# A change to a kernel

A Trainium2 kernel in raw Bass. Each change is traced through the code before it is run; then its result is given, and at the end why.

## The inputs

From the reference program:

~~~python
D_MODEL = 1024
BATCH = 1
SEQ = 256
DEPTH = 2
MLA_HEADS = 16
MLA_Q_RANK = 384
MLA_KV_RANK = 256
MLA_NOPE = 64
MLA_ROPE = 32
MLA_QK = MLA_NOPE + MLA_ROPE
MLA_V = 64
ROPE_THETA = 10000.0
Q_BLOCK = 128
GLA_HEADS = 4
GLA_DK = D_MODEL // 2 // GLA_HEADS
GLA_DV = D_MODEL // GLA_HEADS
GLA_GATE_RANK = 16
GLA_TAU = 16.0
GLA_CHUNK = 64
PEER_HEADS = 8
PEER_NKEYS = 128
PEER_EXPERTS = PEER_NKEYS * PEER_NKEYS
PEER_QDIM = 128
PEER_HALF = PEER_QDIM // 2
PEER_TOPK = 16
PEER_BLOCK = 128
NORM_EPS = 1e-6
N_MLA = (DEPTH + 1) // 2
N_GLA = DEPTH // 2
DEPTH_2 = 1
HEAD_DIM = 64
GRID_W = 64
NA_HEADS = 8
NA_KH_MAX = 8
NA_KW = 16
NA_QCB = NA_KW
NA_SPAN = 2 * NA_KW
SW_HEADS = 8
SW_KV_HEADS = 2
SW_WINDOW = 128
SW_BLOCK = 128
T5_BUCKETS = 32
T5_MAX_DIST = 128
FFN_HIDDEN = -(-8 * D_MODEL // (3 * 256)) * 256
A_W = NA_HEADS * HEAD_DIM
B_QW = SW_HEADS * HEAD_DIM
B_KVW = SW_KV_HEADS * HEAD_DIM
IN_WIDTHS = [A_W, A_W, A_W, B_QW, B_KVW, B_KVW, D_MODEL, D_MODEL]
def setup_inputs(seed=0):
    out = dict(first_inputs(seed))
    for name, value in second_inputs(seed + 1).items():
        if name != "x":
            out[name + "_2"] = value
    return out
def setup_inputs(seed=0):
    import zlib
    import numpy as np
    out = dict(_drawn_inputs(seed))
    spreads = {}
    factors = {'mla_g_q_lat': 4.129,
     'mla_g_kv_lat': 3.557,
     'mla_g_qn': 4.443,
     'mla_g_kn': 4.407,
     'gla_b_g': 7.463,
     'gla_g_on': 4.278,
     'norm_mix_2': 5.561,
     'q_norm_a_2': 8.0,
     'k_norm_a_2': 8.0,
     'rpb_a_2': 6.506,
     'q_norm_b_2': 8.0,
     'k_norm_b_2': 8.0,
     'sink_b_2': 8.0,
     't5_table_2': 8.0,
     'norm_ffn_2': 8.0}
    for name, (base, spread) in spreads.items():
        noise = np.random.default_rng([zlib.crc32(name.encode()), seed]).standard_normal(out[name].shape)
        drawn = base * np.exp(spread * noise) if base else spread * noise
        out[name] = __import__('jax').numpy.asarray(drawn.astype(out[name].dtype))
    for name, factor in factors.items():
        out[name] = (out[name] * factor).astype(out[name].dtype)
    return out
~~~

## The kernel

This version passes the check below. Parts that the changes do not touch are left out, as marked.

~~~python
import math
from contextlib import ExitStack
import numpy as np
import concourse.bass as bass
from concourse import mybir
ALU = mybir.AluOpType
ACT = mybir.ActivationFunctionType
AX_X = mybir.AxisListType.X
F32 = mybir.dt.float32
F32R = mybir.dt.float32r
F16 = mybir.dt.float16
I32 = mybir.dt.int32
U32 = mybir.dt.uint32
P = 128
D = 1024
KD = D // P
T = 256
NT = T // P
# ... lines 19 to 24 left out
H_G, DK_G, DV_G, R_G, TAU, CH = 4, 128, 256, 16, 16.0, 64
# ... lines 26 to 28 left out
H_P, NK, TOPK = 8, 128, 16
SLOTS = H_P * TOPK
GATE_UP = 2.0 ** 14
# ... lines 32 to 52 left out
class Signal:
    def __init__(self, sem):
        self.sem, self.base = sem, 0
    def at(self, n):
        return n + self.base
    def advance(self, n):
        self.base += n
    def claim(self, n):
        part = Signal(self.sem)
        part.base = self.base
# ... lines 63 to 66 left out
        self.sem, self.count = sem, 0
# ... lines 68 to 71 left out
RAW, RING = 4, 3
SKEW, SLOT = 16, 1088
AHEAD = RAW + 1
class Kernel:
    def __init__(self, nc, ctx, dram):
        self.nc, self.ctx, self.dram = nc, ctx, dram
        self.signals, self.named = {}, {}
        self.bank = [ctx.enter_context(nc.psum_tensor(f"bank{i}", [P, 512], F32)) for i in range(8)]
# ... lines 80 to 82 left out
        self.ident = self.sb(ctx, "ident", [P, P])
        self.cols = self.sb(ctx, "cols", [P, N_COLS])
        self.rows = self.sb(ctx, "rows", [P, N_ROWS])
# ... lines 86 to 89 left out
        self.hi = self.sb(ctx, "hi", [P, RING, SLOT], F32R)
        self.lo = self.sb(ctx, "lo", [P, RING, SLOT], F32R)
        self.kept = self.sb(ctx, "kept", [P, KD, T])
        self.part = self.sb(ctx, "part", [P, NT, 2])
# ... lines 94 to 98 left out
        self.hi_done, self.lo_dve, self.lo_pool, self.eaten = (
            ctx.enter_context(nc.semaphore(x)) for x in ("hi_done", "lo_dve", "lo_pool", "eaten"))
        self.slabs, self.lo_at, self.lows = [], [], {self.lo_dve: 0, self.lo_pool: 0}
    def sb(self, ctx, name, shape, dt=F32):
        self.named[name] = self.named.get(name, 0) + 1
        return ctx.enter_context(self.nc.sbuf_tensor(f"{name}_{self.named[name]}", shape, dt))
    def sig(self, name):
        if name not in self.signals:
            self.signals[name] = Signal(self.ctx.enter_context(self.nc.semaphore(name)))
        return self.signals[name]
    def col(self, name):
        a, n = COLS[name]
        return self.cols[:, a:a + n]
    def row(self, name):
        a, n = ROWS[name]
        return self.rows[:, a:a + n]
def add_slab(k, src, x, e, low, skew=(0, 0)):
    k.lows[low] += 1
    k.slabs.append((src, x, e, skew))
    k.lo_at.append((low, k.lows[low]))
def weight_stream(k):
# ... lines 120 to 132 left out
    for l in range(2):
        w = k.dram[f"w_query{l}"]
        for c in range(2):
            for b in range(4):
                add_slab(k, rows_of(w, 2 * b, 2, c * 512, 512), 2, 512, k.lo_dve, (SKEW, SKEW))
# ... lines 138 to 144 stand in the diff
                if c0 == G_LOW:
                    add_slab(k, rows_of(w, 0, KD, c0, R_G), KD, R_G, k.lo_dve)
                else:
                    for b in range(4):
# ... lines 149 to 177 left out
def load_slab(k, sp, n):
    if n >= len(k.slabs):
        return
    if n >= RAW:
        low, value = k.lo_at[n - RAW]
# ... lines 183 to 187 left out
def split_hi(k, act, n):
# ... lines 189 to 194 left out
    act.activation(k.hi[:, n % RING, at_hi:at_hi + x * e], k.raw[:, n % RAW, 0:x * e], ACT.Copy).then_inc(k.hi_done, 1)
def split_lo(k, eng, n):
# ... lines 197 to 200 left out
    eng.tensor_tensor(k.lo[:, n % RING, at_lo:at_lo + x * e], k.raw[:, n % RAW, 0:x * e],
                      k.hi[:, n % RING, at_hi:at_hi + x * e].bitcast(F32), ALU.subtract).then_inc(k.lo_at[n][0], 1)
# ... lines 203 to 206 left out
class Norm:
    def __init__(self, k, gain, raw, row, given=False):
        self.k, self.gain, self.given = k, k.col(gain), given
        self.raw, self.row = [k.bank[i] for i in raw], k.bank[row][:, 0:T]
        self.added = k.sig("no_added").claim(0 if given else 4)
        self.squared = k.sig("no_squared").claim(3 if given else 4)
        self.summed = k.sig("no_summed").claim(1 if given else 0)
        self.meaned, self.rooted = (k.sig(f"no_{x}").claim(1) for x in ("meaned", "rooted"))
        self.raised = k.sig("no_raised").claim(KD // 2)
        self.kept_dve, self.kept_act = (k.sig(f"no_{x}").claim(KD // 4) for x in ("kept_dve", "kept_act"))
        self.spread = k.sig("no_spread").claim(1)
        self.whole, self.hi = (k.sig(f"no_{x}").claim(KD) for x in ("whole", "hi"))
        self.lo = k.sig("no_lo").claim(KD)
    def given_square(self, act, junk, a, c):
        k, half = self.k, slice(c * 512, (c + 1) * 512)
        act.activation(junk[:, a, half], k.h[:, a, half], ACT.Square, scale=D ** -0.5,
                       accum_out=k.part[:, a, c:c + 1]).then_inc(self.squared.sem, 1)
    def given_sum(self, dve, junk):
        k, half = self.k, slice(0, 512)
        dve.tensor_tensor_reduce(out=junk[:, 1, half], in0=k.h[:, 1, half], in1=k.h[:, 1, half], scale=1.0 / D, scalar=0.0,
                                 op0=ALU.mult, op1=ALU.add, accum_out=k.part[:, 1, 0:1]).then_inc(self.summed.sem, 1)
    def given_raise(self, pe, a):
        for c in range(KD):
            last = pe.transpose(self.raw[c // 2][:, c % 2 * T + a * P:c % 2 * T + (a + 1) * P],
# ... lines 231 to 239 stand in the diff
        act.activation(ps, k.h[:, a, c * 512:(c + 1) * 512], ACT.Square, scale=D ** -0.5,
                       accum_out=k.part[:, a, c:c + 1]).then_inc(self.squared.sem, 1)
    def raise_all(self, pe):
        for n in range(KD // 2):
            if n % 2 == 0:
                pe.wait_ge(self.added.sem, self.added.at(n + 2))
# ... lines 246 to 249 left out
            last.then_inc(self.raised.sem, 1)
    def mean(self, dve):
        k = self.k
        dve.wait_ge(self.squared.sem, self.squared.at(3 if self.given else 4))
        if self.given:
            dve.wait_ge(self.summed.sem, self.summed.at(1))
        dve.scalar_tensor_tensor(out=k.mean[:], in0=k.part[:, :, 0], scalar=EPS, in1=k.part[:, :, 1], op0=ALU.add,
                                 op1=ALU.add).then_inc(self.meaned.sem, 1)
# ... lines 258 to 261 left out
    def spread_row(self, pe):
# ... lines 263 to 267 left out
        last.then_inc(self.spread.sem, 1)
# ... lines 269 to 291 left out
        part = k.kept[:, c, :]
        dve.scalar_tensor_tensor(out=part, in0=part, scalar=self.gain[:, c:c + 1], in1=self.row, op0=ALU.mult, op1=ALU.mult)\
           .then_inc(self.whole.sem, 1)
    def high(self, act, c0, c1):
        k = self.k
        for c in range(c0, c1):
            act.wait_ge(self.whole.sem, self.whole.at(c + 1))
            act.activation(k.xh[:, c, :], k.kept[:, c, :], ACT.Copy).then_inc(self.hi.sem, 1)
# ... lines 300 to 304 left out
    def low(self, dve, c0, c1):
        if c0 == 0:
            self.scale(dve, 0)
            self.scale(dve, 1)
        for c in range(c0, c1):
            self.lower(dve, c)
            if c + 2 < KD:
                self.scale(dve, c + 2)
# ... lines 313 to 335 left out
def mla(k, norm, after):
    first_part = k.sig("bd_first_part")
# ... lines 338 to 343 left out
     scored, masked, powered, turned, pt_act, pt_dve, valued, o_done, o_turned, o_hi, o_lo) = (
# ... lines 345 to 351 left out
    with ExitStack() as ctx:
# ... lines 353 to 390 left out
        both = k.sb(ctx, "ml_both", [P, NT, H_MLA])
# ... lines 392 to 415 left out
        with k.nc.Block() as block:
# ... lines 417 to 421 left out
                sp.dma_start(k.cols[:], k.dram["cols"]).then_inc(cols_up.sem, 16)
# ... lines 423 to 426 left out
                    sp.dma_start(k.rows[:, 0:at_freq], k.dram["rows"][:, 0:at_freq]).then_inc(rows_up.sem, 16)
# ... lines 428 to 432 left out
            def _(pe):
                def down(g, tiles, n_cols, first, stop):
# ... lines 435 to 440 left out
                    for ps, c0, width, clear in tiles if g else ():
                        for x in range(2):
# ... lines 443 to 445 left out
                            pe.matmul(ps, k.hi[:, r, cols], k.xl[:, kt0 + x], start=False, stop=False,
                                      skip_group_check=True)
# ... lines 448 to 845 left out
            def _(dve):
# ... lines 847 to 1074 left out
                dve.wait_ge(first_part.sem, first_part.at(1))
# ... lines 1076 to 1082 left out
    for x in (pt_act, pt_dve):
        x.advance(H_MLA // 2)
    for x in (o_done, o_turned):
        x.advance(2)
    for x in (o_hi, o_lo):
# ... lines 1088 to 1101 stand in the diff
        self.flat, self.at = flat, 0
    def take(self, n, dt=F32):
        part = self.flat[:, self.at:self.at + n]
# ... lines 1105 to 1129 stand in the diff
        s = spare.take(NT * H_P * 2 * NK).rearrange("p (a h c n) -> p a h c n", a=NT, h=H_P, c=2)
        top = spare.take(G * 2 * TOPK).rearrange("p (g c x) -> p g c x", g=G, c=2)
        at = spare.take(G * 2 * TOPK, U32).rearrange("p (g c x) -> p g c x", g=G, c=2)
        best = spare.take(G * TOPK).rearrange("p (g x) -> p g x", g=G)
        pos = spare.take(G * TOPK, U32).rearrange("p (g x) -> p g x", g=G)
        half = spare.take(2 * G * TOPK, U32).rearrange("p (c g x) -> p c g x", c=2, g=G)
        halff = spare.take(2 * G * TOPK).rearrange("p (c g x) -> p c g x", c=2, g=G)
# ... lines 1137 to 1142 stand in the diff
        atf = k.bank[6][:].rearrange("p (g c x) -> p g c x", g=G, c=2)
        def first_ps(i):
# ... lines 1145 to 1150 stand in the diff
            return k.bank[6 + g % 2]
        def grouped(i):
            return sum(slab_of(g) < i for g in range(GROUPS))
        def gated_before(i):
            return gated.at(i - LEAD)
        with k.nc.Block() as block:
            @block.sync
            def _(sp):
                sp.wait_ge(zeroed.sem, zeroed.at(1))
# ... lines 1160 to 1167 stand in the diff
                    c, b, r = n // 4, n % 4, (s0 + n) % RING
                    if c == 0 and b:
                        norm.ready(pe, 2 * b + 2)
                    pe.wait_ge(k.hi_done, s0 + n + 1)
# ... lines 1172 to 1175 left out
                    for w in range(4 if n else 0):
                        ps = k.bank[4 + 2 * c + w // 2][:, w % 2 * T:(w % 2 + 1) * T]
                        for x in range(2):
# ... lines 1179 to 1181 left out
                            pe.matmul(ps, hi[:, r, cols], k.xl[:, 2 * b + x], start=False, stop=False,
                                      skip_group_check=True)
                    pe.wait_ge(*k.lo_at[s0 + n])
# ... lines 1185 to 1196 left out
                def first(i):
                    r = (u0 + i) % RING
                    if i >= 3:
                        j = i - 3
                        if j > LEAD:
                            pe.wait_ge(gated.sem, gated_before(j))
# ... lines 1203 to 1206 left out
                    if i >= LEAD:
                        for c in range(KD - 1):
                            pe.matmul(k.bank[i % 3][:], hi[:, r, c * P:(c + 1) * P],
                                      k.xx[:, c].rearrange("p s t -> p (s t)"), start=(c == 0), stop=False,
                                      skip_group_check=True)
# ... lines 1212 to 1216 left out
                    pe.wait_ge(*k.lo_at[u0 + i])
# ... lines 1218 to 1221 left out
                    if i >= LEAD:
                        last = pe.matmul(k.bank[i % 3][:], hi[:, r, (KD - 1) * P:KD * P],
                                         k.xx[:, KD - 1].rearrange("p s t -> p (s t)"), start=False, stop=True,
                                         skip_group_check=True)
                    last.then_inc(k.eaten, 1)
                def turn_slots():
                    pe.wait_ge(ranked.sem, ranked.at(1))
# ... lines 1229 to 1235 left out
                    last.then_inc(turned.sem, 1)
                def sums(g):
                    pe.wait_ge(hotted.sem, hotted.at(g + 1))
                    pe.wait_ge(lowered.sem, lowered.at(g + 1))
                    if g >= 2:
                        pe.wait_ge(applied.sem, applied.at(g - 1))
                    for t in range(GROUP):
                        for hot in (hot_h, hot_l):
# ... lines 1244 to 1279 stand in the diff
                first(0)
                pe.wait_ge(keyed.sem, keyed.at(32))
                pe.wait_ge(q_act.sem, q_act.at(2))
                pe.wait_ge(q_dve.sem, q_dve.at(2))
# ... lines 1284 to 1292 left out
                    if i == TURN:
                        turn_slots()
                    if i in GROUP_AT:
                        sums(GROUP_AT[i])
# ... lines 1297 to 1309 stand in the diff
                def turned_query(c):
                    act.wait_ge(k.eaten, s0 + 4 * c + 4)
                    act.activation(qt[:, 4 * c:4 * c + 2].rearrange("p h t -> p (h t)"), k.bank[4 + 2 * c][:], ACT.Copy)\
                        .then_inc(q_act.sem, 1)
# ... lines 1314 to 1318 left out
                def bend(i):
                    g = grouped(i)
                    if i >= LEAD:
                        act.wait_ge(folded.sem, folded.at(i - LEAD + 1))
                    else:
# ... lines 1324 to 1333 stand in the diff
                    act.activation(hidden[:, slab_of(g) + 1:, g * GROUP:(g + 1) * GROUP],
                                   group_ps(g)[:].rearrange("p (t i) -> p i t", t=GROUP)[:, slab_of(g) + 1:], ACT.Copy,
                                   scale=1.0 / GATE_UP).then_inc(spread.sem, 1)
                def low_gates(g):
                    act.wait_ge(hotted.sem, hotted.at(g + 1))
                    if g >= 2:
                        act.wait_ge(summed.sem, summed.at(g - 1))
# ... lines 1341 to 1344 left out
                    last.then_inc(lowered.sem, 1)
                def split_middle(v):
                    if v == 0:
                        act.wait_ge(applied.sem, applied.at(GROUPS))
                    if v > LEAD:
# ... lines 1350 to 1356 stand in the diff
                for n in range(SLABS):
                    if V0 <= n < SLABS - 2:
                        split_middle(n - V0 + 2)
                    if n < SLABS - 1:
# ... lines 1361 to 1370 left out
                    if 0 <= i < NK:
                        bend(i)
                        if i == LEAD - 10:
                            act.wait_ge(raised.sem, raised.at(1))
                            act.activation(gate, gate, ACT.Exp).then_inc(powered.sem, 1)
                        if i == LEAD - 1:
                            low_gates(0)
                            low_gates(1)
                        if i in GROUP_AT:
                            keep_sums(GROUP_AT[i])
                            if GROUP_AT[i] + 2 < GROUPS:
# ... lines 1382 to 1387 stand in the diff
            @block.vector
            def _(dve):
                def ordered(steps):
                    for ins in steps:
                        last = ins
                    k.dve_chain.link(dve, last)
                def turned_query(c):
                    dve.wait_ge(k.eaten, s0 + 4 * c + 4)
                    dve.tensor_copy(qt[:, 4 * c + 2:4 * c + 4].rearrange("p h t -> p (h t)"), k.bank[5 + 2 * c][:])\
                        .then_inc(q_dve.sem, 1)
# ... lines 1398 to 1401 left out
                def top16(rows):
                    ordered(dve.max(m[:, 0:8], v) for v, m, _ in rows)
                    ordered(dve.max_index(i[:, 0:8], m[:, 0:8], v) for v, m, i in rows)
                    ordered(dve.match_replace(v, m[:, 0:8], v, -3.0e38) for v, m, _ in rows)
                    ordered(dve.max(m[:, 8:16], v) for v, m, _ in rows)
# ... lines 1407 to 1413 stand in the diff
                    wide = [P, G, TOPK, TOPK]
                    ordered([dve.tensor_copy(atf, at),
                             dve.tensor_tensor(cand, top[:, :, 0].unsqueeze(3).broadcast_to(wide),
                                               top[:, :, 1].unsqueeze(2).broadcast_to(wide), ALU.add)])
                    top16([(cand[:, g].rearrange("p a b -> p (a b)"), best[:, g], pos[:, g]) for g in range(G)])
                    dve.tensor_tensor(gate, best, best[:, :, 0:1].broadcast_to([P, G, TOPK]), ALU.subtract)\
                       .then_inc(raised.sem, 1)
# ... lines 1421 to 1423 left out
                    for c in range(2):
                        ordered([dve.tensor_tensor(cand, halff[:, c].unsqueeze(3).broadcast_to(wide),
                                                   few.unsqueeze(1).unsqueeze(1).broadcast_to(wide), ALU.is_equal)])
                        ordered([dve.tensor_tensor(cand, cand, atf[:, :, c].unsqueeze(2).broadcast_to(wide), ALU.mult)])
                        ordered([dve.tensor_reduce(expert[:, c], cand, AX_X, ALU.add)])
                    dve.wait_ge(powered.sem, powered.at(1))
                    ordered([dve.tensor_reduce(total, gate, AX_X, ALU.add)])
# ... lines 1431 to 1441 stand in the diff
                def one_hots(g):
                    if g >= 2:
                        dve.wait_ge(lowered.sem, lowered.at(g - 1))
                        dve.wait_ge(summed.sem, summed.at(g - 1))
                    each = numbers.unsqueeze(1).broadcast_to([P, GROUP, NK])
                    dve.tensor_tensor(hot_ps(g)[:].rearrange("p (t i) -> p t i", t=GROUP), each, over(0, g),
                                      ALU.is_equal).then_inc(equal.sem, 1)
                    dve.tensor_tensor(hot_j[:, g % 2], each, over(1, g), ALU.is_equal)
                    dve.wait_ge(equal.sem, equal.at(g + 1))
                    dve.tensor_tensor(hot_h[:, g % 2], hot_ps(g)[:].rearrange("p (t i) -> p t i", t=GROUP), over(2, g),
                                      ALU.mult).then_inc(hotted.sem, 1)
                def fold(i):
                    dve.wait_ge(k.eaten, u0 + i + 1)
                    if i >= LEAD + 2:
                        dve.wait_ge(bent.sem, bent.at(i - 1))
                    dve.tensor_reduce(whole[:, i % 2], k.bank[i % 3][:].rearrange("p (s t) -> p t s", s=2), AX_X, ALU.add)\
                       .then_inc(folded.sem, 1)
                def gate_slab(i):
                    cut = grouped(i) * GROUP
                    dve.wait_ge(bent.sem, bent.at(i + 1))
                    dve.wait_ge(spread.sem, spread.at(grouped(i)))
                    dve.tensor_tensor(hidden[:, i, 0:cut], hidden[:, i, 0:cut], first_ps(i)[:, 0:cut], ALU.mult)\
                        .then_inc(gated.sem, 1)
                def apply(g):
                    dve.wait_ge(bent.sem, bent.at(slab_of(g) + 1))
                    dve.wait_ge(spread.sem, spread.at(g + 1))
                    part = hidden[:, 0:slab_of(g) + 1, g * GROUP:(g + 1) * GROUP]
                    dve.scalar_tensor_tensor(out=part, in0=group_ps(g)[:].rearrange("p (t i) -> p i t", t=GROUP)
                                             [:, 0:slab_of(g) + 1], scalar=1.0 / GATE_UP, in1=part, op0=ALU.mult,
# ... lines 1471 to 1478 stand in the diff
                split_lo(k, dve, s0 + 2)
                norm.low(dve, 6, KD)
                for n in range(RING, Q_SLABS):
                    split_lo(k, dve, s0 + n)
# ... lines 1483 to 1490 left out
                for i in range(LEAD, NK):
# ... lines 1492 to 1501 left out
                    if i >= NK - 2:
                        split_middle(i - NK + 2)
                for v in range(NK):
                    if v + 2 < NK:
# ... lines 1506 to 1527 stand in the diff
        x.advance(4)
    scored.advance(H_P)
    keyed.advance(32)
G_SLABS = 33
LOW_SLAB, K_SLAB, V_SLAB, R_SLAB, O_SLAB = 4, 5, 9, 17, 25
UNITS = ((0, 0), (0, 1), (1, 0), (1, 1))
END_ORDER = ((0, 0), (1, 0), (0, 1), (1, 1))
def gla(k, s0, norm, after):
    first_part = k.sig("bd_first_part")
    names = ("w2", "q_act", "q_dve", "k_act", "k_dve", "low", "made", "folded", "cut", "logged", "summed", "powered",
             "scaled", "v_act", "v_dve", "masked", "weighed", "copied", "selected", "turned", "keyed_act", "keyed_dve",
# ... lines 1539 to 1545 stand in the diff
        qt = k.sb(ctx, "gl_qt", [P, H_G, T])
        kt = k.sb(ctx, "gl_kt", [P, H_G, T])
        low = k.sb(ctx, "gl_low", [R_G, T])
        w2 = k.sb(ctx, "gl_w2", [R_G, H_G * DK_G])
        z = k.sb(ctx, "gl_z", [P, H_G, T])
# ... lines 1551 to 1559 left out
        at = k.sb(ctx, "gl_at", [P, N, P])
# ... lines 1561 to 1571 left out
        def rows(n):
# ... lines 1573 to 1579 left out
        with k.nc.Block() as block:
# ... lines 1581 to 1586 left out
            def _(pe):
                def across(g, bank, b):
# ... lines 1589 to 1594 left out
                    for w in range(4 if g else 0):
                        ps = k.bank[bank + w // 2][:, w % 2 * T:(w % 2 + 1) * T]
                        for x in range(2):
# ... lines 1598 to 1600 left out
                            pe.matmul(ps, k.hi[:, r, cols], k.xl[:, 2 * b + x], start=False, stop=False,
                                      skip_group_check=True)
# ... lines 1603 to 1680 left out
                def mix(u):
                    p, a = UNITS[u]
                    for h in (2 * p, 2 * p + 1):
                        cols = slice(h % 2 * DV_G, (h % 2 + 1) * DV_G)
                        last = pe.matmul(k.bank[u][:, cols], at[:, h * NT + a],
                                         v[:, a, h * DV_G:(h + 1) * DV_G], start=True, stop=False,
                                         skip_group_check=True)
                        for n in (2 * a, 2 * a + 1):
                            if n:
                                last = pe.matmul(k.bank[u][rows(n), cols], qd[:, h, n * CH:(n + 1) * CH],
                                                 state[:, n - 1, h], start=False, stop=True, skip_group_check=True)
                    last.then_inc(mixed.sem, 1)
# ... lines 1693 to 1758 left out
            def _(pool):
# ... lines 1760 to 1763 left out
                for r in range(2):
                    part = at[r * CH:(r + 1) * CH, :, r * CH:(r + 1) * CH]
                    k.pool_chain.link(pool, pool.affine_select(out=part, in_=part, compare_op=ALU.is_ge, fill=0.0,
                                                               base=0, pattern=[[0, N], [1, CH]],
                                                               channel_multiplier=-1))
# ... lines 1769 to 1781 left out
            def _(act):
# ... lines 1783 to 1790 left out
                def high(u):
                    p, a = UNITS[u]
                    act.wait_ge(rolled.sem, rolled.at(u + 1))
                    act.activation(k.xh[:, 4 * p:4 * p + 4, a * P:(a + 1) * P],
                                   k.bank[u][:].rearrange("p (c t) -> p c t", t=P), ACT.Copy).then_inc(y_hi.sem, 1)
# ... lines 1796 to 1798 left out
                for g in range(G_SLABS):
# ... lines 1800 to 1842 left out
                    if g == R_SLAB:
                        act.wait_ge(masked.sem, masked.at(1))
                        act.wait_ge(weighed.sem, weighed.at(1))
                        for r in range(2):
                            half = slice(r * CH, (r + 1) * CH)
# ... lines 1848 to 1870 left out
            def _(dve):
                def link(ins):
                    k.dve_chain.link(dve, ins)
                def gate(u):
# ... lines 1875 to 1990 left out
def second_block(k, s0, norm, after):
    first_part = k.sig("bd_first_part")
# ... lines 1993 to 1998 left out
     ya_done, y_done, y_hi, y_lo, opened) = (k.sig(f"at_{x}" if x in HEAD_STEPS else f"sb_{x}") for x in names)
    qk_hi, qk_lo = k.sig("gl_y_hi"), k.sig("gl_y_lo")
    bias_in = [k.sig(f"sb_bias_in{h}") for h in range(4)]
    end = s0 + B2_SLABS
    with ExitStack() as ctx:
# ... lines 2004 to 2019 left out
        gates = k.sb(ctx, "sb_gates", [P, 4, 2, 512])
# ... lines 2021 to 2035 left out
        def half(h):
# ... lines 2037 to 2062 left out
        with k.nc.Block() as block:
# ... lines 2064 to 2073 left out
            def _(pe):
                def across(g, banks, xh, xl, kt0, first, stop):
# ... lines 2076 to 2081 left out
                    for w in range(4 if g > AQ else 0):
                        ps = k.bank[banks + w // 2][:, w % 2 * T:(w % 2 + 1) * T]
                        for x in range(2):
# ... lines 2085 to 2087 left out
                            pe.matmul(ps, k.hi[:, r, cols], xl[:, kt0 + x], start=False, stop=False,
                                      skip_group_check=True)
# ... lines 2090 to 2546 left out
    bent_up, folded, middle, m_hi, m_lo, stepped, done, stored = (
        k.sig(f"pe_{x}" if x in ("bent", "folded", "m_hi", "m_lo") else f"ff_{x}") for x in names)
    order = ffn_order()
    end = s0 + len(order)
    with ExitStack() as ctx:
        bent = k.sb(ctx, "ff_bent", [P, 2, T])
        mid = k.sb(ctx, "ff_mid", [P, 2, T])
        whole = k.sb(ctx, "ff_whole", [P, 2, 2, T])
        mh = k.sb(ctx, "ff_mh", [P, 2, T], F32R)
        ml = k.sb(ctx, "ff_ml", [P, 2, T], F32R)
# ... lines 2557 to 2560 left out
        def second_ps(a, c):
            return k.bank[4 + 2 * a + c][:]
# ... lines 2563 to 2687 left out
    half = 16
# ... lines 2689 to 2699 left out
    col = {
        "attn0": attn_norm_g[0], "attn1": attn_norm_g[1], "ffn0": ffn_norm_g[0], "ffn1": ffn_norm_g[1],
        "mix2": norm_mix_2[0], "ffn2": norm_ffn_2[0], "q_lat": mla_g_q_lat[0], "kv_lat": mla_g_kv_lat[0],
        "b_g": gla_b_g[0], "one": np.ones(D, np.float32), "eps": np.full(P, EPS, np.float32),
    }
    freq = np.float32(10000.0) ** (-np.arange(HALF, dtype=np.float32) / np.float32(HALF))
    row = {"qn": mla_g_qn[0], "kn": mla_g_kn[0], "on": gla_g_on[0], "qa": q_norm_a_2[0], "ka": k_norm_a_2[0],
           "qb": q_norm_b_2[0], "kb": k_norm_b_2[0], "sink": sink_b_2[0], "freq": freq}
# ... lines 2708 to 2739 left out
    dram = {n: nc.dram_tensor(f"in_{n}", a.shape, mybir.dt.from_np(a.dtype), kind="ExternalInput").ap()
            for n, a in arrays.items()}
# ... lines 2742 to 2745 left out
~~~

## The check

Each version is built for the chip and then run in the instruction-level simulator with its race detector on. The run must end, and the outputs must be finite and agree with the reference within bounds. A version can fail by a data race, a semaphore race, a deadlock, NaN or inf, wrong values, a read of memory that it has not written, or a refusal by the build. The simulator fills memory that was never written with NaN and refuses most reads of bytes that still belong to an earlier tile.

## Change 1, to the kernel above

~~~diff
--- before.py
+++ after.py
@@ -138,7 +138,7 @@
         for i in range(NK):
             add_slab(k, k.dram["peer_u"][l, i], KD, P, k.lo_pool, (0 if i >= LEAD else SKEW, SKEW))
         for i in range(NK):
-            add_slab(k, k.dram["peer_v"][l, i].unsqueeze(1), 1, D, k.lo_dve)
+            add_slab(k, k.dram["peer_v"][l, i].unsqueeze(1), 1, D, k.lo_dve, (0, SKEW))
         if l == 0:
             w = k.dram["gla_w_in"]
             for c0 in (G_Q, G_LOW, G_K, G_V, G_V + 512, G_R, G_R + 512):
@@ -231,9 +231,9 @@
                                 self.k.h[:, a, c * P:(c + 1) * P], self.k.ident[:])
             if a and c % 2:
                 last.then_inc(self.raised.sem, 1)
-    def add(self, dve, a, c, ps):
-        part = self.k.h[:, a, c * 512:(c + 1) * 512]
-        dve.tensor_tensor(part, part, ps, ALU.add).then_inc(self.added.sem, 1)
+    def add(self, dve, a, c, ps, rows=P):
+        part = self.k.h[0:rows, a, c * 512:(c + 1) * 512]
+        dve.tensor_tensor(part, part, ps[0:rows], ALU.add).then_inc(self.added.sem, 1)
     def square(self, act, n, a, c, ps):
         k = self.k
         act.wait_ge(self.added.sem, self.added.at(n + 1))
@@ -1088,14 +1088,24 @@
         x.advance(4)
 OUT_ORDER = ((0, 0), (1, 0), (0, 1), (1, 1), (2, 0), (3, 0), (2, 1), (3, 1))
 GROUP = 4
-GROUPS = T // GROUP
+TS = 32
+TD = T - TS
+ASIDE = P // TS
+PICKS = SLOTS // ASIDE
+STAGED = 8
+GROUPS = TD // GROUP
 Q_SLABS = 8
 U0, V0 = Q_SLABS, Q_SLABS + NK
 SLABS = Q_SLABS + 2 * NK
 TURN, LEAD = 41, 44
 def slab_of(g):
-    return LEAD + g * 5 // 4
+    return LEAD + g * 7 // 5
+BOTH = ("q_act", "q_dve", "summed", "powered", "turned", "gated", "added", "mixed")
 V_ORDER = ((0, 0), (1, 0), (0, 1), (1, 1))
+V_BANK = (4, 5, 6, 7, 3, 2, 0, 1)
+TAIL = 5
+PICK_AT = {14 + 3 * n: n for n in range(PICKS)}
+MERGE_AT = 114
 GROUP_AT = {slab_of(g): g for g in range(GROUPS)}
 class Carver:
     def __init__(self, flat):
@@ -1105,25 +1115,38 @@
         self.at += n
         return part if dt is F32 else part.bitcast(dt)
 def peer(k, l, s0, norm, after):
-    first_part = k.sig("bd_first_part")
     G = NT * H_P
     names = ("q_act", "q_dve", "zeroed", "keyed", "scored", "s_act", "s_dve", "counted", "raised", "powered",
-             "ranked", "turned", "equal", "hotted", "lowered", "summed", "spread", "applied", "bent", "gated", "m_hi", "m_lo", "folded")
+             "ranked", "turned", "equal", "hotted", "lowered", "summed", "spread", "applied", "bent", "gated", "m_hi", "m_lo", "folded",
+             "placed", "mixed", "added", "merged", "halved", "joined", "returned")
     (q_act, q_dve, zeroed, keyed, scored, s_act, s_dve, counted, raised, powered, ranked, turned, equal, hotted,
-     lowered, summed, spread, applied, bent, gated, m_hi, m_lo, folded) = (k.sig(f"pe_{x}") for x in names)
+     lowered, summed, spread, applied, bent, gated, m_hi, m_lo, folded, placed, mixed, added, merged, halved, joined,
+     returned) = (k.sig(f"pg_{x}" if x in BOTH else f"pe_{x}") for x in names)
+    written = [k.sig(f"pe_written{x}") for x in range(2)]
+    picked = [k.sig(f"pe_picked{x}") for x in range(2)]
     hi, lo = k.hi, k.lo
+    aside = k.nc.dram_tensor(f"pe_aside{l}", (NK, NK, TS), F32).ap()
+    v_rows = k.dram["peer_v"].rearrange("l i j d -> (l i j) d")
     u0, v0, end = s0 + U0, s0 + V0, s0 + SLABS
     with ExitStack() as ctx:
-        hidden = k.sb(ctx, "pe_hidden", [P, NK, T])
+        hidden = k.sb(ctx, "pe_hidden", [P, NK, TD])
         hot_j = k.sb(ctx, "pe_hot_j", [P, 2, GROUP, NK], F16)
         hot_h = k.sb(ctx, "pe_hot_h", [P, 2, GROUP, NK], F16)
         hot_l = k.sb(ctx, "pe_hot_l", [P, 2, GROUP, NK], F16)
-        slots = k.sb(ctx, "pe_slots", [P, 4, T])
-        gate_16 = k.sb(ctx, "pe_gate_16", [P, T], F16)
-        mh = k.sb(ctx, "pe_mh", [P, 2, T], F32R)
-        ml = k.sb(ctx, "pe_ml", [P, 2, T], F32R)
+        slots = k.sb(ctx, "pe_slots", [P, 4, TD])
+        gate_16 = k.sb(ctx, "pe_gate_16", [P, TD], F16)
+        middle = k.sb(ctx, "pe_middle", [P, 2, 2, TD], F32R)
         count = k.sb(ctx, "pe_count", [P, NK], I32)
         whole = k.sb(ctx, "pe_whole", [P, 2, T])
+        stage = k.sb(ctx, "pe_stage", [P, 2, STAGED, TS])
+        found = k.sb(ctx, "pe_found", [P, 2, D])
+        sums_aside = k.sb(ctx, "pe_sums_aside", [P, D])
+        picks = k.sb(ctx, "pe_picks", [P, 3, PICKS], I32)
+        seen = k.sb(ctx, "pe_seen", [P, PICKS])
+        weight = k.sb(ctx, "pe_weight", [P, PICKS])
+        low_sums = hidden[:, 0:KD, :]
+        sums_t = hidden[:, KD:2 * KD, :]
+        others = hidden[:, 2 * KD:2 * KD + 14, :].rearrange("p i t -> p (i t)")
         spare = Carver(hidden[:, NK // 2:, :].rearrange("p i t -> p (i t)"))
         qt = spare.take(H_P * T).rearrange("p (h t) -> p h t", h=H_P)
         keys = spare.take(2 * NK)
@@ -1137,6 +1160,10 @@
         expert = spare.take(2 * G * TOPK).rearrange("p (c g x) -> p c g x", c=2, g=G)
         gate = spare.take(G * TOPK).rearrange("p (g x) -> p g x", g=G)
         total = spare.take(G)
+        lane_i = spare.take(1, I32)
+        lane = spare.take(1)
+        number = spare.take(2 * SLOTS).rearrange("p (c x) -> p c x", c=2)
+        packed = found[:, 0, 0:3 * SLOTS].bitcast(I32).rearrange("p (c x) -> p c x", c=3)
         cand = s.rearrange("p a h c (x y) -> p (a h) (c x) y", y=TOPK)
         numbers = k.bank[3][:, 0:NK]
         few = k.bank[3][:, 0:TOPK]
@@ -1145,6 +1172,12 @@
             return k.bank[i % 3][:, 0:T]
         def second_ps(a, c):
             return k.bank[4 + 2 * a + c][:]
+        def high_sum(c):
+            return k.bank[V_BANK[c]][:, 0:TD]
+        def low_sum(c):
+            return k.bank[V_BANK[c]][:, TD:2 * TD]
+        def stage_of(i):
+            return stage[:, i // STAGED % 2, i % STAGED]
         def group_ps(g):
             return k.bank[4 + g % 2]
         def hot_ps(g):
@@ -1160,8 +1193,22 @@
                 for c in range(2):
                     sp.dma_start(keys[c * 64:(c + 1) * 64, c * NK:(c + 1) * NK],
                                  k.dram["sub_keys"][l, :, c, :]).then_inc(keyed.sem, 16)
+                def put_aside(b):
+                    sp.wait_ge(bent.sem, bent.at(STAGED * b + STAGED))
+                    sp.dma_start(aside[:, STAGED * b:STAGED * (b + 1), :], stage[:, b % 2])\
+                        .then_inc(written[b % 2].sem, 16)
+                def place_picks():
+                    sp.wait_ge(ranked.sem, ranked.at(2))
+                    for g in range(ASIDE):
+                        sp.dma_start(picks[g * TS:(g + 1) * TS], packed[P - TS:P, :, g * PICKS:(g + 1) * PICKS])\
+                            .then_inc(placed.sem, 16)
                 for n in range(s0 + AHEAD, end + AHEAD):
                     load_slab(k, sp, n)
+                    i = n - u0 - STAGED
+                    if i == TURN + 2:
+                        place_picks()
+                    if 0 <= i < NK and i % STAGED == STAGED - 1:
+                        put_aside(i // STAGED)
             @block.tensor
             def _(pe):
                 def query(n):
@@ -1244,36 +1291,47 @@
                             last = pe.matmul(group_ps(g)[:, t * NK:(t + 1) * NK], hot_j[:, g % 2, t], hot[:, g % 2, t],
                                              start=(hot is hot_h), stop=(hot is hot_l))
                     last.then_inc(summed.sem, 1)
+                def high(v, c):
+                    cols = hi[:, (v0 + v) % RING, c * P:(c + 1) * P]
+                    if v < NK - TAIL:
+                        pe.matmul(k.bank[V_BANK[c]][:, 0:2 * TD], cols, middle[:, v % 2].rearrange("p s t -> p (s t)"),
+                                  start=(v == 0), stop=False, skip_group_check=True)
+                    else:
+                        for s in range(2):
+                            pe.matmul(high_sum(c), cols, middle[:, v % 2, s], start=False, stop=False,
+                                      skip_group_check=True)
+                def low(v, c):
+                    return pe.matmul(high_sum(c) if v >= NK - TAIL else low_sum(c),
+                                     lo[:, (v0 + v) % RING, SKEW + c * P:SKEW + (c + 1) * P], middle[:, v % 2, 0],
+                                     start=False, stop=(v == NK - 1), skip_group_check=True)
                 def second(v):
-                    r = (v0 + v) % RING
                     pe.wait_ge(m_lo.sem, m_lo.at(v + 1))
                     pe.wait_ge(k.hi_done, v0 + v + 1)
-                    for c in range(2):
-                        half = slice(c * 512, (c + 1) * 512)
-                        for a in range(NT):
-                            tok = slice(a * P, (a + 1) * P)
-                            pe.matmul(second_ps(a, c), mh[:, v % 2, tok], hi[:, r, half], start=(v == 0), stop=False)
-                            pe.matmul(second_ps(a, c), ml[:, v % 2, tok], hi[:, r, half], start=False, stop=False)
-                    pe.wait_ge(*k.lo_at[v0 + v])
-                    for c in range(2):
-                        half = slice(c * 512, (c + 1) * 512)
-                        for a in range(NT):
-                            tok = slice(a * P, (a + 1) * P)
-                            last = pe.matmul(second_ps(a, c), mh[:, v % 2, tok], lo[:, r, half], start=False,
-                                             stop=(v == NK - 1))
+                    for part in (range(0, 5), range(5, KD)) if v == 0 else (range(KD),):
+                        for c in part:
+                            if v == 0 and V_BANK[c] < 3:
+                                pe.wait_ge(gated.sem, gated_before(NK - 1 - (NK - 1 - V_BANK[c]) % 3))
+                            high(v, c)
+                        pe.wait_ge(*k.lo_at[v0 + v])
+                        for c in part:
+                            last = low(v, c)
                     last.then_inc(k.eaten, 1)
                 def last_second():
                     v = NK - 1
-                    r = (v0 + v) % RING
                     pe.wait_ge(m_lo.sem, m_lo.at(v + 1))
                     pe.wait_ge(k.hi_done, v0 + v + 1)
                     pe.wait_ge(*k.lo_at[v0 + v])
-                    for n, (a, c) in enumerate(V_ORDER):
-                        half, tok = slice(c * 512, (c + 1) * 512), slice(a * P, (a + 1) * P)
-                        pe.matmul(second_ps(a, c), mh[:, v % 2, tok], hi[:, r, half], start=False, stop=False)
-                        pe.matmul(second_ps(a, c), ml[:, v % 2, tok], hi[:, r, half], start=False, stop=False)
-                        pe.matmul(second_ps(a, c), mh[:, v % 2, tok], lo[:, r, half], start=False, stop=True)\
-                          .then_inc((first_part.sem if n < 3 else k.eaten), 1)
+                    for c in range(KD):
+                        high(v, c)
+                        low(v, c).then_inc((joined.sem if c < KD - 1 else k.eaten), 1)
+                def turn_back():
+                    for a, half in V_ORDER:
+                        pe.wait_ge(added.sem, added.at(4 * half + 4))
+                        tok = slice(a * P, min((a + 1) * P, TD))
+                        for x in range(4):
+                            last = pe.transpose(second_ps(a, half)[0:tok.stop - tok.start, x * P:(x + 1) * P],
+                                                sums_t[:, 4 * half + x, tok], k.ident[:])
+                        last.then_inc(returned.sem, 1)
                 norm.spread_row(pe)
                 for n in range(Q_SLABS):
                     query(n)
@@ -1297,13 +1355,32 @@
                 for v in range(NK - 1):
                     second(v)
                 last_second()
+                turn_back()
                 after.raise_all(pe)
             @block.gpsimd
             def _(pool):
                 pool.memset(keys, 0.0).then_inc(zeroed.sem, 1)
-                pool.iota(count[:], [[1, NK]], base=0, channel_multiplier=0).then_inc(counted.sem, 1)
+                pool.iota(count[:], [[1, NK]], base=0, channel_multiplier=0)
+                pool.iota(lane_i, [[1, 1]], base=TS - P, channel_multiplier=1).then_inc(counted.sem, 1)
                 for i in range(NK):
                     split_lo(k, pool, u0 + i)
+                pool.wait_ge(placed.sem, placed.at(16 * ASIDE))
+                for x in range(2):
+                    pool.wait_ge(written[x].sem, written[x].at(8 * NK // STAGED))
+                for n in range(PICKS):
+                    if n >= 2:
+                        pool.wait_ge(mixed.sem, mixed.at(n - 1))
+                    pool.indirect_dma_start(seen[:, n:n + 1], None, aside.rearrange("j i t -> (j i t)").unsqueeze(1),
+                                            bass.IndirectOffsetOnAxis(ap=picks[:, 1, n:n + 1], axis=0))\
+                        .then_inc(picked[n % 2].sem, 16)
+                    pool.indirect_dma_start(found[:, n % 2], None, v_rows,
+                                            bass.IndirectOffsetOnAxis(ap=picks[:, 0, n:n + 1], axis=0),
+                                            element_offset=l * NK * NK * D)\
+                        .then_inc(picked[n % 2].sem, 16)
+                pool.wait_ge(mixed.sem, mixed.at(PICKS))
+                for g in range(ASIDE - 1):
+                    pool.dma_start(others[P - TS:P, g * D:(g + 1) * D], sums_aside[g * TS:(g + 1) * TS])\
+                        .then_inc(merged.sem, 16)
                 after.roots(pool)
             @block.scalar
             def _(act):
@@ -1324,10 +1401,14 @@
                         act.wait_ge(k.eaten, u0 + i + 1)
                     ps, cut = first_ps(i), g * GROUP
                     made = whole[:, i % 2] if i >= LEAD else ps
+                    b = i // STAGED
+                    if b >= 2 and i % STAGED == 0:
+                        act.wait_ge(written[b % 2].sem, written[b % 2].at(16 * (b // 2)))
+                    last = act.activation(stage_of(i), made[:, TD:T], ACT.Gelu)
                     if cut:
                         last = act.activation(ps[:, 0:cut], made[:, 0:cut], ACT.Gelu)
-                    if cut < T:
-                        last = act.activation(hidden[:, i, cut:], made[:, cut:], ACT.Gelu)
+                    if cut < TD:
+                        last = act.activation(hidden[:, i, cut:], made[:, cut:TD], ACT.Gelu)
                     last.then_inc(bent.sem, 1)
                 def keep_sums(g):
                     act.wait_ge(summed.sem, summed.at(g + 1))
@@ -1350,7 +1431,10 @@
                         act.wait_ge(gated.sem, gated_before(v))
                     if v >= 2:
                         act.wait_ge(k.eaten, v0 + v - 1)
-                    act.activation(mh[:, v % 2], hidden[:, v], ACT.Copy).then_inc(m_hi.sem, 1)
+                    act.activation(middle[:, v % 2, 0], hidden[:, v], ACT.Copy).then_inc(m_hi.sem, 1)
+                def keep_low_sum(c):
+                    act.wait_ge(k.eaten, v0 + NK - TAIL)
+                    act.activation(low_sums[:, c], low_sum(c), ACT.Copy).then_inc(halved.sem, 1)
                 norm.high(act, 0, 4)
                 split_hi(k, act, s0 + 2)
                 norm.high(act, 4, KD)
@@ -1382,6 +1466,10 @@
                                 low_gates(GROUP_AT[i] + 2)
                         if i >= NK - 2:
                             split_middle(i - NK + 2)
+                    v = n - V0
+                    if NK - TAIL <= v < NK - 1:
+                        for c in (2 * (v - NK + TAIL), 2 * (v - NK + TAIL) + 1):
+                            keep_low_sum(c)
                 for n, (a, c) in enumerate(V_ORDER):
                     after.square(act, n, a, c, second_ps(a, c))
                 after.keep_act(act)
@@ -1407,7 +1495,7 @@
                     ordered(dve.max_index(i[:, 8:16], m[:, 8:16], v) for v, m, i in rows)
                 def rank():
                     dve.wait_ge(counted.sem, counted.at(1))
-                    ordered([dve.tensor_copy(numbers, count[:])])
+                    ordered([dve.tensor_copy(numbers, count[:]), dve.tensor_copy(lane, lane_i)])
                     dve.wait_ge(s_act.sem, s_act.at(4))
                     dve.wait_ge(s_dve.sem, s_dve.at(4))
                     top16([(s[:, g // H_P, g % H_P, c], top[:, g, c], at[:, g, c]) for g in range(G) for c in range(2)])
@@ -1431,11 +1519,20 @@
                     ordered([dve.reciprocal(total, total)])
                     dve.tensor_tensor(gate, gate, total.unsqueeze(2).broadcast_to([P, G, TOPK]), ALU.mult)\
                        .then_inc(ranked.sem, 1)
+                    row, col, gates = (x.rearrange("p g x -> p (g x)")
+                                       for x in (expert[:, 0, H_P:], expert[:, 1, H_P:], gate[:, H_P:]))
+                    ordered([dve.scalar_tensor_tensor(out=number[:, 0], in0=row, scalar=float(NK), in1=col, op0=ALU.mult,
+                                                      op1=ALU.add),
+                             dve.tensor_scalar(number[:, 1], row, float(TS), lane, ALU.mult, ALU.add)])
+                    ordered([dve.scalar_tensor_tensor(out=number[:, 1], in0=col, scalar=float(NK * TS), in1=number[:, 1],
+                                                      op0=ALU.mult, op1=ALU.add)])
+                    dve.tensor_copy(packed[:, 2].bitcast(F32), gates)
+                    dve.tensor_copy(packed[:, 0:2], number).then_inc(ranked.sem, 1)
                     dve.wait_ge(turned.sem, turned.at(1))
-                    ordered([dve.tensor_copy(slots[:, 0:2].rearrange("p c t -> p (c t)"), k.bank[6][:]),
-                             dve.tensor_scalar(gate_16[:], k.bank[7][:, 0:T], GATE_UP, None, ALU.mult)])
+                    ordered([dve.tensor_copy(slots[:, 0:2], k.bank[6][:].rearrange("p (c t) -> p c t", c=2)[:, :, 0:TD]),
+                             dve.tensor_scalar(gate_16[:], k.bank[7][:, 0:TD], GATE_UP, None, ALU.mult)])
                     ordered([dve.tensor_copy(slots[:, 2], gate_16[:]),
-                             dve.scalar_tensor_tensor(out=slots[:, 3], in0=k.bank[7][:, 0:T], scalar=GATE_UP,
+                             dve.scalar_tensor_tensor(out=slots[:, 3], in0=k.bank[7][:, 0:TD], scalar=GATE_UP,
                                                       in1=gate_16[:], op0=ALU.mult, op1=ALU.subtract)])
                 def over(x, g):
                     return slots[:, x, g * GROUP:(g + 1) * GROUP].unsqueeze(2).broadcast_to([P, GROUP, NK])
@@ -1471,8 +1568,32 @@
                                              op1=ALU.mult).then_inc(applied.sem, 1)
                 def split_middle(v):
                     dve.wait_ge(m_hi.sem, m_hi.at(v + 1))
-                    dve.tensor_tensor(ml[:, v % 2], hidden[:, v], mh[:, v % 2].bitcast(F32), ALU.subtract)\
+                    dve.tensor_tensor(middle[:, v % 2, 1], hidden[:, v], middle[:, v % 2, 0].bitcast(F32), ALU.subtract)\
                         .then_inc(m_lo.sem, 1)
+                def mix(n):
+                    dve.wait_ge(picked[n % 2].sem, picked[n % 2].at(32 * (n // 2) + 32))
+                    ordered([dve.tensor_tensor(weight[:, n:n + 1], seen[:, n:n + 1], picks[:, 2, n:n + 1].bitcast(F32),
+                                               ALU.mult)])
+                    if n == 0:
+                        dve.tensor_scalar(sums_aside[:], found[:, 0], weight[:, 0:1], None, ALU.mult)\
+                           .then_inc(mixed.sem, 1)
+                    else:
+                        dve.wait_ge(mixed.sem, mixed.at(n))
+                        dve.scalar_tensor_tensor(out=sums_aside[:], in0=found[:, n % 2], scalar=weight[:, n:n + 1],
+                                                 in1=sums_aside[:], op0=ALU.mult, op1=ALU.add).then_inc(mixed.sem, 1)
+                def merge():
+                    dve.wait_ge(merged.sem, merged.at(16 * (ASIDE - 1)))
+                    part = k.h[P - TS:P, NT - 1, :]
+                    for g in range(ASIDE):
+                        ordered([dve.tensor_tensor(part, part, others[P - TS:P, g * D:(g + 1) * D] if g < ASIDE - 1
+                                                   else sums_aside[P - TS:P], ALU.add)])
+                def join(c):
+                    if c < KD - 1:
+                        dve.wait_ge(joined.sem, joined.at(c + 1))
+                    else:
+                        dve.wait_ge(k.eaten, end)
+                    dve.wait_ge(halved.sem, halved.at(c + 1))
+                    dve.tensor_tensor(sums_t[:, c], high_sum(c), low_sums[:, c], ALU.add).then_inc(added.sem, 1)
                 norm.low(dve, 0, 4)
                 split_lo(k, dve, s0 + 1)
                 norm.low(dve, 4, 6)
@@ -1506,22 +1627,36 @@
                         split_middle(v + 2)
                     if v < NK - 2:
                         split_lo(k, dve, v0 + v + RING)
+                    if v in PICK_AT:
+                        mix(PICK_AT[v])
+                    if v == MERGE_AT:
+                        merge()
+                for c in range(KD):
+                    join(c)
                 for n, (a, c) in enumerate(V_ORDER):
-                    if n < 3:
-                        dve.wait_ge(first_part.sem, first_part.at(n + 1))
-                    else:
-                        dve.wait_ge(k.eaten, end)
-                    after.add(dve, a, c, second_ps(a, c))
+                    dve.wait_ge(returned.sem, returned.at(n + 1))
+                    after.add(dve, a, c, second_ps(a, c), P if a == 0 else P - TS)
                 after.keep_dve(dve)
-    first_part.advance(3)
+    placed.advance(16 * ASIDE)
+    merged.advance(16 * (ASIDE - 1))
+    mixed.advance(PICKS)
+    for x in (added, halved):
+        x.advance(KD)
+    joined.advance(KD - 1)
+    returned.advance(len(V_ORDER))
+    for x in written:
+        x.advance(8 * NK // STAGED)
+    for x in picked:
+        x.advance(16 * PICKS)
     for x in (bent, m_hi, m_lo):
         x.advance(NK)
     gated.advance(NK - LEAD - 1)
     folded.advance(NK - LEAD)
     for x in (equal, hotted, lowered, summed, spread, applied):
         x.advance(GROUPS)
-    for x in (zeroed, counted, raised, powered, ranked, turned):
+    for x in (zeroed, counted, raised, powered, turned):
         x.advance(1)
+    ranked.advance(2)
     for x in (q_act, q_dve):
         x.advance(2)
     for x in (s_act, s_dve):
@@ -1539,7 +1674,7 @@
              "added", "carried", "opened", "gained", "mixed", "squared", "rooted", "gated", "rolled", "y_hi", "y_lo")
     (w2_in, q_act, q_dve, k_act, k_dve, low_out, made, folded, cut, logged, summed, powered, scaled, v_act, v_dve, masked,
      weighed, copied, selected, turned, keyed_act, keyed_dve, added, carried, opened, gained, mixed, squared, rooted,
-     gated, rolled, y_hi, y_lo) = (k.sig(f"gl_{x}") for x in names)
+     gated, rolled, y_hi, y_lo) = (k.sig(f"pg_{x}" if x in BOTH else f"gl_{x}") for x in names)
     end = s0 + G_SLABS
     N = H_G * NT
     with ExitStack() as ctx:
~~~

### Trace

1. The diff, hunk by hunk.
 - `peer_v` slabs get skew `(0, SKEW)`, which moves their `lo` bytes.
 - `Norm.add` gets `rows`.
 - Constants: TS=32, TD=224, ASIDE=4, PICKS=32, STAGED=8, GROUPS=56, a new `slab_of`, `BOTH`, `V_BANK`, TAIL=5.
 - `peer` gets new signals, a DRAM `aside` and new tiles `middle`, `stage`, `found`, `sums_aside`, `picks`, `seen`, `weight`. It also gets views of `hidden` and the `lane`/`number`/`packed` views.
 - sync gets `put_aside` and `place_picks`.
 - PE gets `high`/`low` on eight banks and `turn_back`.
 - gpsimd gets a second iota, gathers and merging DMAs.
 - ACT gets stage writes and `keep_low_sum`.
 - DVE gets packing, `mix`, `merge` and `join`.
 - Advances change at the end of `peer`; in `gla` only signal names change.

2. Space in `hidden`'s spare half: 64·224 = 14336 words. Taken: 2048+256+4096+512+512+256+256+512+512+512+256+16+1+1+256 = 10002. It fits. Per partition, `hidden` shrinks by 16384 B, `slots` by 512, the middle pair by 512 and `gate_16` by 64. The additions are 2048+8192+4096+384+256 = 14976 B. The net is a decrease of 2496 B.

3. V slab offsets: `low` reads `SKEW + c*P` to 16+1024 = 1040, under SLOT 1088. `high` reads from 0, matching hi skew 0. The two agree.

4. Indices. Partition 96 of the second tile is token 224, and the iota base TS-P = -96 gives lane 0 there. `number[:, 0]` = 128·row+col, matching `(i j)` in `v_rows`. `number[:, 1]` = 32·row + lane + 4096·col. `aside` is [j partition][slab i][t], so its strides are 4096, 32, 1. The maximum is 524287, exact in fp32. `packed` gets two copies and the second raises `ranked` to 2; the Trainium skill's TensorE and PSUM pages describe the VectorE queue as strict FIFO. Does `packed[:, 2]` read `gate` before its unlinked write lands? Two `ordered` links stand between, so it does not.

5. Stage ring. Block b writes half b%2. At b=2 ACT waits for `written[0]` at 16, which `put_aside(0)` posts; at b=15 it waits for 16·7 on `written[1]`. Each signal totals 128 = `8 * NK // STAGED`. `put_aside(b)` waits for `bent` 8b+8 after slab u0+8b+15 is requested, so PE and ACT already have slab u0+8b+7. The last one comes at n = v0+7, inside the range. `place_picks` comes at i=43 and needs `ranked` 2, which DVE raises before waiting on `turned`. No cycle appears.

6. Gathers. Pool waits `placed` 64 and both `written` signals at 128, then issues n=0 and 1. For n=2 it waits `mixed` 1, so `found[:, 0]` is free. `mix(0)` waits `picked[0]` 32, `mix(2)` waits 64 and `mix(31)` waits `picked[1]` 512. A parity's next pair is issued only after the former was consumed, so an early count cannot meet a wait. `packed` lies in `found[:, 0]`; the `placed` wait precedes the overwrite. `mix(31)` runs at v=107 and `merge` at 114. The merge DMAs write slabs 16 to 29 (3072 of 3136 words), whose ACT and DVE reads precede `mix(31)`. `merged` reaches 48.

7. Accumulation. At v=0 `high` with start writes columns 0:448; `low` adds into 224:448 without start, where bits are set. Banks 4, 5, 6, 7 and 3 come first, behind `m_lo` 1. That follows ACT's wait for `applied` 56 and DVE's last one-hots. Banks 2, 0, 1 wait for gates 125, 126, 127, and each is congruent to its bank mod 3. The last group is at slab 121, before 126. From v=123 every product enters 0:224, so the low half is final at eaten v0+123.

8. Does ACT's `keep_low_sum` collide with PE? At v=123 ACT reads `bank[4][:, 224:448]` while PE may run `second(124)` into `bank[4][:, 0:224]`. The bytes are disjoint, so there is no byte race. The Trainium skill's PSUM page says two engines in one bank and quadrant at the same time raise PSUM_COLLISION even at disjoint columns. No printed wait holds PE off during `keep_low_sum`. This remains an open hazard if the detector treats banks as units; the split into column halves closes it only by bytes.

9. Tail. `joined` supplies 7 increments, and c=7 waits `eaten` at end. `halved` gets 8 in ACT trips v=123..126. `low_sums` and `sums_t` occupy slabs 0 to 15, consumed long before. `turn_back` half 0 waits `added` 4, so banks 4 to 7 were read; half 1 waits 8. Outputs are 128 and 96 rows with identity 128×128. `after.add` covers 96 rows for a=1, and rows 96:128 of `k.h` were completed by `merge` on the same DVE before `added`, so no row is missed or doubled. Banks 0 to 3 are read before `added` 8, hence before `raise_all`.

10. Shared names. All eight members of `BOTH` are advanced by `peer`: q 2, summed 56, powered and turned 1, gated 83, added 8, mixed 32. Does `gla` advance them before the second `peer`? No such line appears in the diff, and the end of `gla` is left out, so this cannot be settled from print.

11. Overwriting the spare area: `keep_sums(0)` at slab 44 writes slabs 45 and up, over `gate` and `number`. It follows `summed`, which follows `hotted` from DVE, issued after packing. Only `found` then holds the packed data. The area is safe.

12. Forecast. The data paths, counts and buffer reuse traced here hold. The riskiest new access is `low_sum(c)` read by ACT beside PE's tail matmuls; eaten v0+123 together with the tail's move to columns 0:224 orders the bytes. A bank-level reading would make it B, and a missing advance in `gla` would also fail. Neither is established for this check by a printed line, so a narrow pass is expected.

Verdict before the run: it passes the check (chance of passing: 57 in 100).

### Result

The version failed with a data race.

~~~text
PsumBankConflict: PSUM bank conflict (core 0): Activation READ(bank4) and the earlier PE WRITE(bank4) both use PSUM bank 4, partitions 0-31, and nothing orders them: the earlier instruction is PE instruction #5701 and engine Activation is only synchronized with PE instructions through #5684.
Prior Instruction I-8295 :  PE Matmult wait:S[lo_dve]>=161 out=[dt.float32@bank4_set:[[512, 128], [1, 224]]] in=[dt.float32r@pe_middle_1_set:[[896, 128], [1, 224]], dt.float32r@lo_1_set+16:[[3264, 128], [1, 128]]] start_tensor_calc=False stop_tensor_calc=False tile_size=(128, 128) tile_position=(0, 0) 
Current Instruction I-10983 : ACT Activation wait:S[eaten]>=287 out=[dt.float32@pe_hidden_1_set:[[28672, 128], [1, 224]]] in=[dt.float32@bank4_set+224:[[512, 128], [1, 224]], 0, 1, 0] func=ActivationFunctionType.Copy  update:S[pe_halved]++1
~~~

## Trying a fix

Step 8 found it. `eaten` 287 is v0+123, which covers PE through #5684, the end of v=122. #5701 is v=123's first `low`, into bank4. ACT must read each bank after its last PE write and before DVE's `join`; holding PE at v=123 would deadlock with `split_middle(125)`.

~~~diff
--- before.py
+++ after.py
@@ -1434,5 +1434,8 @@
                     act.activation(middle[:, v % 2, 0], hidden[:, v], ACT.Copy).then_inc(m_hi.sem, 1)
                 def keep_low_sum(c):
-                    act.wait_ge(k.eaten, v0 + NK - TAIL)
+                    if c < KD - 1:
+                        act.wait_ge(joined.sem, joined.at(c + 1))
+                    else:
+                        act.wait_ge(k.eaten, end)
                     act.activation(low_sums[:, c], low_sum(c), ACT.Copy).then_inc(halved.sem, 1)
                 norm.high(act, 0, 4)
@@ -1467,8 +1470,6 @@
                         if i >= NK - 2:
                             split_middle(i - NK + 2)
-                    v = n - V0
-                    if NK - TAIL <= v < NK - 1:
-                        for c in (2 * (v - NK + TAIL), 2 * (v - NK + TAIL) + 1):
-                            keep_low_sum(c)
+                for c in range(KD):
+                    keep_low_sum(c)
                 for n, (a, c) in enumerate(V_ORDER):
                     after.square(act, n, a, c, second_ps(a, c))
~~~

Each bank now passes from PE's last product to ACT through `joined` or `eaten`, then to DVE through `halved`, then back to PE through `added`. `halved` still totals 8, and PE's last products wait for none of these reads, so no cycle appears. No space is added. The remaining risk is a later fault that the early stop hid, likely in `turn_back` or in the signal bases shared with `gla`, whose advances are left out. Chance of passing: 76 in 100.

The patched version passed the check.

The run confirms that one wait per bank closes the conflict; it was not made on a chip. The cause given before the patch names the wrong V slabs: "#5684, the end of v=122" is the end of v=123, since ACT passed `split_middle(125)`'s wait for v0+124, and #5701 is v=124's first `low`. That text also says that ACT "must read each bank after its last PE write", which is stricter than the rule: an earlier read would also do if PE's later writes to that bank waited for it. The patch cures the fault. It gives up the copies during the tail, and `TAIL`'s move to `high_sum` no longer serves them.

## Why change 1 failed

The deciding rule is in the message and on the Trainium skill's PSUM page: TensorE's writes and another engine's reads must be ordered by bank and quadrant, since disjoint columns still collide. Before the change only DVE read these sums, after `first_part` or `eaten` for each bank's last product. On a chip, an overlap in time could raise status 1004 and return wrong data.

The trace in hindsight. Step 8 found the right pair, `bank[4][:, 224:448]` against `second(124)`, cited the bank rule and noted that no printed wait holds PE off. It then left the matter as "an open hazard if the detector treats banks as units". Step 12 went wrong by weighing disjoint bytes above that rule: "eaten v0+123 together with the tail's move to columns 0:224 orders the bytes". It assumed that byte order suffices. The check fails a version for a data race, and the cited page gives bank × quadrant as the unit to order, so the missing wait was reason enough to forecast a failure.

Step 12 also said that neither possible failure was established by a printed line. The `keep_low_sum` wait, `high_sum(c) if v >= NK - TAIL` and the four tail trips are all printed. Step 10's possible missing advance in `gla` was never established. The patched version leaves those names unchanged and passes, so the check shows no such fault.

To carry over. When a change lets one engine read part of a PSUM bank while TensorE still accumulates in other columns of it, look for waits that order every TensorE write to that bank, in the quadrants read, either before the read or after it, whichever columns the write touches. A wait for the last write to the columns read is not enough while writes to other columns of the bank may follow.
